# A change to a kernel

A Trainium2 kernel in Tile. Each change is traced through the code before it is run; then its result is given, and at the end why.

## The inputs

From the reference program:

~~~python
D_MODEL = 1024
BATCH = 1
SEQ = 512
DEPTH = 2
N_MIXERS = 2
N_RET = (DEPTH + 1) // 2
N_FOX = DEPTH // 2
D_PLE = 256
D_FF = 2816
EPS = 1e-6
RET_DK = 256
RET_HEADS = D_MODEL // RET_DK
RET_DV = 2 * RET_DK
RET_CHUNK = 128
ROPE_BASE = 10000.0
RET_IN = RET_HEADS * (2 * RET_DK + 2 * RET_DV)
FOX_DH = 64
FOX_HEADS = D_MODEL // FOX_DH
FOX_BLOCK = 128
FOX_IN = 3 * FOX_HEADS * FOX_DH + FOX_HEADS
kernel_name = "hybrid_retention_forgetting_attention_macaron"
_drawn_inputs = setup_inputs
def setup_inputs(seed: int = 0) -> dict:
    key = jax.random.key(seed)
    ks = jax.random.split(key, 14)
    f32 = jnp.float32
    nrm = lambda k, shape, fan: jax.random.normal(k, shape, f32) * (fan ** -0.5)
    return {
        "x": jax.random.normal(ks[0], (BATCH, SEQ, D_MODEL), f32),
        "p": jax.random.normal(ks[1], (DEPTH, BATCH, SEQ, D_PLE), f32),
        "norm_w": 1.0 + 0.02 * jax.random.normal(ks[2], (DEPTH, 4, D_MODEL), f32),
        "ffn_w_in": nrm(ks[3], (DEPTH, 2, D_MODEL, 2 * D_FF), D_MODEL),
        "ffn_w_out": nrm(ks[4], (DEPTH, 2, D_FF, D_MODEL), D_FF),
        "ret_w_in": nrm(ks[5], (N_RET, D_MODEL, RET_IN), D_MODEL),
        "ret_gn_w": 1.0 + 0.02 * jax.random.normal(ks[6], (N_RET, RET_HEADS, RET_DV), f32),
        "ret_w_out": nrm(ks[7], (N_RET, RET_HEADS * RET_DV, D_MODEL), RET_HEADS * RET_DV),
        "fox_w_in": nrm(ks[8], (N_FOX, D_MODEL, FOX_IN), D_MODEL),
        "fox_b_f": jax.random.uniform(ks[9], (N_FOX, FOX_HEADS), f32, 1.0, 4.0),
        "fox_w_out": nrm(ks[10], (N_FOX, D_MODEL, D_MODEL), D_MODEL),
        "ple_w_proj": nrm(ks[11], (DEPTH, D_PLE, D_MODEL), D_PLE),
        "ple_w_gate": nrm(ks[12], (DEPTH, D_MODEL, D_MODEL), D_MODEL),
        "final_norm_w": 1.0 + 0.02 * jax.random.normal(ks[13], (D_MODEL,), f32),
    }
def setup_inputs(seed=0):
    import zlib
    import numpy as np
    out = dict(_drawn_inputs(seed))
    spreads = {}
    factors = {}
    for name, (base, spread) in spreads.items():
        noise = np.random.default_rng([zlib.crc32(name.encode()), seed]).standard_normal(out[name].shape)
        drawn = base * np.exp(spread * noise) if base else spread * noise
        out[name] = __import__('jax').numpy.asarray(drawn.astype(out[name].dtype))
    for name, factor in factors.items():
        out[name] = (out[name] * factor).astype(out[name].dtype)
    return out
~~~

## The kernel

This version passes the check below.

~~~python
import math
from contextlib import ExitStack
import numpy as np
import concourse.bass as bass
import concourse.tile as tile
from concourse import mybir
from concourse._compat import with_exitstack
from concourse.masks import make_identity
F32 = mybir.dt.float32
F32R = mybir.dt.float32r
AF = mybir.ActivationFunctionType
ALU = mybir.AluOpType
AX = mybir.AxisListType
P = 128
S = 512
D = 1024
KB = D // P
NT = S // P
DFF = 2816
NF = DFF // P
EPS = 1e-6
RH = 4
FH = 16
LOOKAHEAD = 3
KEPT = 6
class Weights:
    def __init__(self, nc, raw_pool, split_pool):
        self.nc, self.raw_pool, self.split_pool = nc, raw_pool, split_pool
        self.plan, self.ready, self.used = [], [], 0
        self.low = nc.vector
        self.limit = None
    def emit(self, upto):
        nc = self.nc
        while len(self.ready) < min(upto, self.limit):
            src = self.plan[len(self.ready)]
            n = src.shape[1]
            raw = self.raw_pool.tile([P, 1024], F32, name="wraw")
            hi = self.split_pool.tile([P, 1024], F32R, name="whi")
            lo = self.split_pool.tile([P, 1024], F32R, name="wlo")
            nc.sync.dma_start(out=raw[:, :n], in_=src)
            nc.scalar.copy(hi[:, :n], raw[:, :n])
            self.low.tensor_tensor(
                out=lo[:, :n], in0=raw[:, :n], in1=hi[:, :n].bitcast(F32), op=ALU.subtract
            )
            self.ready.append((hi, lo))
    def emit_parts(self, count, width):
        nc = self.nc
        tiles = [
            (
                self.raw_pool.tile([P, 1024], F32, name="wraw"),
                self.split_pool.tile([P, 1024], F32R, name="whi"),
                self.split_pool.tile([P, 1024], F32R, name="wlo"),
            )
            for _ in range(count)
        ]
        for c in range(0, 1024, width):
            cs = slice(c, c + width)
            for src, (raw, hi, lo) in zip(self.plan, tiles):
                nc.sync.dma_start(out=raw[:, cs], in_=src[:, cs])
                nc.vector.tensor_copy(hi[:, cs], raw[:, cs])
                nc.vector.tensor_tensor(
                    out=lo[:, cs], in0=raw[:, cs], in1=hi[:, cs].bitcast(F32), op=ALU.subtract
                )
            yield
        self.ready += [(hi, lo) for _, hi, lo in tiles]
    def take(self, src):
        assert self.plan[self.used] is src
        self.emit(self.used + 1 + LOOKAHEAD)
        self.used += 1
        return self.ready[self.used - 1]
@with_exitstack
def trunk(ctx, tc, a):
    nc = tc.nc
    ctx.enter_context(tc.manual_schedule(engines={mybir.EngineType.PE}))
    const = ctx.enter_context(tc.tile_pool(name="const", bufs=1))
    hpool = ctx.enter_context(tc.tile_pool(name="hpool", bufs=1))
    hnpool = ctx.enter_context(tc.tile_pool(name="hnpool", bufs=KB))
    wraw = ctx.enter_context(tc.tile_pool(name="wraw", bufs=3))
    wsplit = ctx.enter_context(tc.tile_pool(name="wsplit", bufs=LOOKAHEAD + 1))
    tmp = ctx.enter_context(tc.tile_pool(name="tmp", bufs=7))
    stat = ctx.enter_context(tc.tile_pool(name="stat", bufs=1))
    psum = ctx.enter_context(tc.tile_pool(name="psum", bufs=8, space=bass.MemoryType.PSUM))
    dram = ctx.enter_context(tc.tile_pool(name="dram", bufs=1, space=bass.MemoryType.DRAM))
    W = Weights(nc, wraw, wsplit)
    ffn_src = []
    for i in range(4):
        ins = [(a["ffn_w_in"][i, m], a["ffn_w_in"][i, NF + m]) for m in range(NF)]
        outs = [
            [a["ffn_w_out"][i, m][:, k0 * P : k1 * P] for k0, k1 in ((0, 8), (8, 16), (16, 22))]
            for m in range(KB)
        ]
        ffn_src.append((ins, outs))
    ret_qk = [[a["ret_qk"][c] for c in (2 * h, 2 * h + 1, 8 + 2 * h, 9 + 2 * h)] for h in range(RH)]
    ret_v = [[a["ret_v"][h][:, c * 1024 : (c + 1) * 1024] for c in range(4)] for h in range(RH)]
    ret_g = [[a["ret_g"][4 * h + c] for c in range(4)] for h in range(RH)]
    ret_o = [[a["ret_o"][h, c] for c in range(4)] for h in range(RH)]
    fox_qk = [[a["fox_qk"][8 + p], a["fox_qk"][p]] for p in range(8)]
    fox_v = [[a["fox_v"][h][:, c * 1024 : (c + 1) * 1024] for c in range(4)] for h in range(2)]
    fox_o = [[a["fox_o"][h, c] for c in range(4)] for h in range(2)]
    ple_g = [[a["ple_gate"][l, m] for m in range(KB)] for l in range(2)]
    ple_p = [[a["ple_proj"][l, c] for c in range(2)] for l in range(2)]
    def plan_ffn(i):
        for g, u in ffn_src[i][0]:
            W.plan += [g, u]
        for cs in ffn_src[i][1]:
            W.plan += cs
    def plan_ple(l):
        for m in range(KB):
            if m % 4 == 0:
                W.plan.append(ple_p[l][m // 4])
            W.plan.append(ple_g[l][m])
    plan_ffn(0)
    for h in range(RH):
        W.plan += ret_qk[h] + ret_v[h]
        if 0 < h < RH - 1:
            W.plan += ret_o[h - 1]
        W.plan += ret_g[h]
    W.plan += ret_o[RH - 2] + ret_o[RH - 1]
    plan_ffn(1)
    plan_ple(0)
    plan_ffn(2)
    W.plan.append(a["fox_f"])
    W.plan += fox_v[0]
    for p in range(8):
        W.plan += fox_qk[p]
        if p == 5:
            W.plan += fox_v[1]
    W.plan += fox_o[0] + fox_o[1]
    plan_ffn(3)
    plan_ple(1)
    W.limit = len(W.plan) - KEPT
    h = [hpool.tile([P, S], F32, name=f"h{b}") for b in range(KB)]
    small = const.tile([P, 89], F32, name="small")
    nc.scalar.dma_start(out=small, in_=a["small"])
    nw = lambda n: small[:, n * 8 : n * 8 + 8]
    fw = small[:, 64:72]
    gnw = small[:, 72:88]
    bf = small[0:FH, 88:89]
    xv = a["xT"].rearrange("(b p) t -> b p t", p=P)
    for b in range(KB):
        nc.scalar.dma_start(out=h[b], in_=xv[b])
    ones = const.tile([P, P], F32, name="ones")
    nc.vector.memset(ones, 1.0)
    ones_r = const.tile([P, P], F32R, name="ones_r")
    nc.vector.memset(ones_r.bitcast(F32), 1.0)
    ident = const.tile([P, P], F32, name="ident")
    make_identity(nc, ident)
    def bank():
        return psum.tile([P, S], F32, name="bank")
    def temp(dtype=F32):
        return tmp.tile([P, S], dtype, name="tmp")
    def split(src, hi, lo, scale=None):
        if scale is None:
            nc.scalar.copy(hi, src)
            nc.vector.tensor_tensor(out=lo, in0=src, in1=hi.bitcast(F32), op=ALU.subtract)
        else:
            nc.scalar.activation(hi, src, AF.Identity, scale=scale)
            nc.vector.scalar_tensor_tensor(
                out=lo, in0=src, scalar=scale, in1=hi.bitcast(F32), op0=ALU.mult, op1=ALU.subtract
            )
    def mm3(out, wh, wl, xh, xl, first, last):
        nc.tensor.matmul(out, wh, xh, start=first, stop=False)
        nc.tensor.matmul(out, wh, xl, start=False, stop=False)
        nc.tensor.matmul(out, wl, xh, start=False, stop=last)
    def over_features(acc):
        hi, lo = temp(F32R), temp(F32R)
        split(acc, hi, lo)
        total = bank()
        nc.tensor.matmul(total, ones_r, hi, start=True, stop=False)
        nc.tensor.matmul(total, ones_r, lo, start=False, stop=True)
        return total
    class Norm:
        def __init__(self, gain):
            self.gain, self.hi, self.lo, self.acc = gain, [], [], None
        def halves(self, b):
            hi = hnpool.tile([P, S], F32R, name="hnhi")
            lo = hnpool.tile([P, S], F32R, name="hnlo")
            split(h[b], hi, lo, self.gain[:, b : b + 1])
            self.hi.append(hi)
            self.lo.append(lo)
        def square(self, b, ts_=slice(0, S)):
            if self.acc is None:
                self.acc = stat.tile([P, S], F32, name="acc")
            if b == 0:
                nc.scalar.activation(self.acc[:, ts_], h[b][:, ts_], AF.Square)
            else:
                sq = temp()[:, ts_]
                nc.scalar.activation(sq, h[b][:, ts_], AF.Square)
                nc.gpsimd.tensor_tensor(out=self.acc[:, ts_], in0=self.acc[:, ts_], in1=sq, op=ALU.add)
        def block(self, b):
            self.halves(b)
            self.square(b)
        def rows(self):
            self.r = stat.tile([P, S], F32, name="rows")
            rsqrt(self.r, over_features(self.acc), 1.0 / D)
            return self.r
        def columns(self):
            total = bank()
            for j in range(NT):
                nc.tensor.matmul(
                    total[:, 2 * j : 2 * j + 2], self.acc[:, j * P : (j + 1) * P], ones[:, 0:2],
                    start=True, stop=True,
                )
            self.c = stat.tile([P, NT], F32, name="cols")
            rsqrt(self.c, total[:, 0 : 2 * NT : 2], 1.0 / D, cols=True)
            return self.c
    def rsqrt(out, src, scale, cols=False):
        if cols:
            n = out.shape[1]
            v, t = (stat.tile([P, n], F32, name=x)[:, :] for x in ("cv", "ct"))
        else:
            v, t = temp(), temp()
        nc.vector.tensor_scalar(out=v, in0=src, scalar1=scale, scalar2=EPS, op0=ALU.mult, op1=ALU.add)
        nc.scalar.activation(t, v, AF.Sqrt)
        nc.vector.reciprocal(out, t)
        nc.vector.tensor_tensor(out=t, in0=out, in1=out, op=ALU.mult)
        nc.vector.tensor_tensor(out=t, in0=t, in1=v, op=ALU.mult)
        nc.vector.tensor_scalar(out=t, in0=t, scalar1=-0.5, scalar2=1.5, op0=ALU.mult, op1=ALU.add)
        nc.vector.tensor_tensor(out=out, in0=out, in1=t, op=ALU.mult)
    def proj(src, n):
        wh, wl = W.take(src)
        o = bank()
        for k in range(KB):
            ks = slice(k * P, (k + 1) * P)
            mm3(o, wh[:, ks], wl[:, ks], n.hi[k], n.lo[k], k == 0, k == KB - 1)
        return o
    def ffn(i, n, nxt):
        ins, outs = ffn_src[i]
        with tc.tile_pool(name=f"ffn{i}", bufs=NF, reuse_waits="tile") as pool:
            ahi, alo = [], []
            def finish(g, u):
                sg = temp()
                nc.vector.tensor_tensor(out=sg, in0=g, in1=n.r, op=ALU.mult)
                nc.scalar.activation(sg, sg, AF.Silu)
                nc.vector.tensor_tensor(out=sg, in0=u, in1=sg, op=ALU.mult)
                hi = pool.tile([P, S], F32R, name="ahi")
                lo = pool.tile([P, S], F32R, name="alo")
                split(sg, hi, lo)
                ahi.append(hi)
                alo.append(lo)
            held = None
            for m, (gs, us) in enumerate(ins):
                if i == 0 and m == 0:
                    (gh, gl), (uh, ul) = W.take(gs), W.take(us)
                    g, u = bank(), bank()
                    for k in range(KB):
                        ks = slice(k * P, (k + 1) * P)
                        mm3(g, gh[:, ks], gl[:, ks], n.hi[k], n.lo[k], k == 0, k == KB - 1)
                        mm3(u, uh[:, ks], ul[:, ks], n.hi[k], n.lo[k], k == 0, k == KB - 1)
                else:
                    g = proj(gs, n)
                    u = proj(us, n)
                if m == 0:
                    n.rows()
                else:
                    finish(*held)
                held = (g, u)
            finish(*held)
            for m, cs in enumerate(outs):
                o = bank()
                k = 0
                for c in cs:
                    wh, wl = W.take(c)
                    for j in range(c.shape[1] // P):
                        js = slice(j * P, (j + 1) * P)
                        mm3(o, wh[:, js], wl[:, js], ahi[k], alo[k], k == 0, k == NF - 1)
                        k += 1
                t1 = temp()
                nc.vector.scalar_tensor_tensor(
                    out=t1, in0=o, scalar=0.5, in1=n.r, op0=ALU.mult, op1=ALU.mult
                )
                nc.vector.tensor_tensor(out=h[m], in0=h[m], in1=t1, op=ALU.add)
                nxt.block(m)
    def out_part(srcs, yhi, ylo, nxt, chunks=range(4)):
        for c in chunks:
            wh, wl = W.take(srcs[c])
            for j in range(2):
                m = 2 * c + j
                o = bank()
                for k in range(4):
                    ks = slice((4 * j + k) * P, (4 * j + k + 1) * P)
                    mm3(o, wh[:, ks], wl[:, ks], yhi[k], ylo[k], k == 0, k == 3)
                nc.vector.tensor_tensor(out=h[m], in0=o, in1=h[m], op=ALU.add)
                if nxt is not None:
                    nxt.block(m)
    def v_part(srcs, n):
        os = [bank() for _ in range(NT)]
        for c in range(4):
            wh, wl = W.take(srcs[c])
            for j in range(2):
                k = 2 * c + j
                js = slice(j * S, (j + 1) * S)
                for t in range(NT):
                    ts_ = slice(t * P, (t + 1) * P)
                    xh, xl = n.hi[k][:, ts_], n.lo[k][:, ts_]
                    nc.tensor.matmul(os[t], xh, wh[:, js], start=k == 0, stop=False)
                    nc.tensor.matmul(os[t], xh, wl[:, js], start=False, stop=False)
                    nc.tensor.matmul(os[t], xl, wh[:, js], start=False, stop=k == KB - 1)
        return os
    def retention(n, nxt):
        with tc.tile_pool(name="ret", bufs=1, reuse_waits="tile") as pool:
            cs = pool.tile([P, S], F32, name="cos")
            sn = pool.tile([P, S], F32, name="sin")
            nc.sync.dma_start(out=cs, in_=a["rot"][0])
            nc.sync.dma_start(out=sn, in_=a["rot"][1])
            rk2 = pool.tile([P, NT], F32, name="rk2")
            def rotate(x1, x2):
                out = []
                for s, (p, q, op) in enumerate(((cs, sn, ALU.subtract), (sn, cs, ALU.add))):
                    t1, t2 = temp(), temp()
                    nc.vector.tensor_tensor(out=t1, in0=x1, in1=p, op=ALU.mult)
                    nc.vector.tensor_tensor(out=t2, in0=x2, in1=q, op=ALU.mult)
                    nc.vector.tensor_tensor(out=t1, in0=t1, in1=t2, op=op)
                    hi = pool.tile([P, S], F32R, name="qkhi", bufs=4)
                    lo = pool.tile([P, S], F32R, name="qklo", bufs=4)
                    split(t1, hi, lo)
                    out.append((hi, lo))
                return out
            def squares(os):
                acc = None
                for d in range(4):
                    sq = temp()
                    nc.scalar.activation(sq, os[d], AF.Square)
                    if acc is None:
                        acc = sq
                    else:
                        nc.gpsimd.tensor_tensor(out=acc, in0=acc, in1=sq, op=ALU.add)
                return acc
            def head_scale(acc):
                total = over_features(acc)
                r2 = temp()
                nc.vector.tensor_tensor(out=r2, in0=total, in1=n.r, op=ALU.mult)
                nc.vector.tensor_tensor(out=r2, in0=r2, in1=n.r, op=ALU.mult)
                rn = pool.tile([P, S], F32, name="rn")
                rsqrt(rn, r2, 1.0 / S)
                nc.vector.tensor_tensor(out=rn, in0=rn, in1=n.r, op=ALU.mult)
                return rn
            y = None
            for hd in range(RH):
                dk = pool.tile([P, S], F32, name="decay", bufs=2)
                nc.sync.dma_start(out=dk, in_=a["decay"][hd])
                q1 = proj(ret_qk[hd][0], n)
                q2 = proj(ret_qk[hd][1], n)
                if hd == 0:
                    n.rows()
                    n.columns()
                    nc.vector.tensor_tensor(out=rk2, in0=n.c, in1=n.c, op=ALU.mult)
                q = rotate(q1, q2)
                k1 = proj(ret_qk[hd][2], n)
                k2 = proj(ret_qk[hd][3], n)
                kk = rotate(k1, k2)
                vs = v_part(ret_v[hd], n)
                v = []
                for t in range(NT):
                    hi = pool.tile([P, S], F32R, name="vhi", bufs=NT)
                    lo = pool.tile([P, S], F32R, name="vlo", bufs=NT)
                    split(vs[t], hi, lo)
                    v.append((hi, lo))
                u = []
                for j in range(NT):
                    w = S - j * P
                    s = bank()
                    for b in range(2):
                        ks, qs = slice(j * P, (j + 1) * P), slice(j * P, S)
                        mm3(s[:, :w], kk[b][0][:, ks], kk[b][1][:, ks], q[b][0][:, qs], q[b][1][:, qs],
                            b == 0, b == 1)
                    t1 = temp()
                    nc.vector.scalar_tensor_tensor(
                        out=t1[:, :w], in0=s[:, :w], scalar=rk2[:, j : j + 1], in1=dk[:, :w],
                        op0=ALU.mult, op1=ALU.mult,
                    )
                    hi = pool.tile([P, w], F32R, name=f"uhi{j}")
                    lo = pool.tile([P, w], F32R, name=f"ulo{j}")
                    split(t1[:, :w], hi, lo)
                    u.append((hi, lo))
                sg = []
                def gate(c):
                    g = proj(ret_g[hd][c], n)
                    t1 = temp()
                    nc.vector.tensor_tensor(out=t1, in0=g, in1=n.r, op=ALU.mult)
                    s_ = pool.tile([P, S], F32, name="sg", bufs=4)
                    nc.scalar.activation(s_, t1, AF.Silu)
                    sg.append(s_)
                early = 0 if 0 < hd < RH - 1 else 2
                if not early:
                    out_part(ret_o[hd - 1], y[0], y[1], None)
                for c in range(early):
                    gate(c)
                os = []
                for d in range(4):
                    o = bank()
                    ds_ = slice(d * P, (d + 1) * P)
                    for j in range(NT):
                        mm3(o[:, j * P : S], v[j][0][:, ds_], v[j][1][:, ds_], u[j][0], u[j][1],
                            j == 0, j == NT - 1)
                    os.append(o)
                acc = squares(os)
                gate(early)
                rn = head_scale(acc)
                for c in range(early + 1, 4):
                    gate(c)
                if hd == RH - 1:
                    out_part(ret_o[hd - 1], y[0], y[1], None)
                y = ([], [])
                for d in range(4):
                    t1 = temp()
                    nc.vector.scalar_tensor_tensor(
                        out=t1, in0=os[d], scalar=gnw[:, 4 * hd + d : 4 * hd + d + 1], in1=rn,
                        op0=ALU.mult, op1=ALU.mult,
                    )
                    nc.vector.tensor_tensor(out=t1, in0=t1, in1=sg[d], op=ALU.mult)
                    hi = pool.tile([P, S], F32R, name="yhi", bufs=8)
                    lo = pool.tile([P, S], F32R, name="ylo", bufs=8)
                    split(t1, hi, lo)
                    y[0].append(hi)
                    y[1].append(lo)
            out_part(ret_o[RH - 1], y[0], y[1], nxt)
    def forgetting(n, nxt):
        H = 64
        with tc.tile_pool(name="fox", bufs=1, reuse_waits="tile") as pool:
            cdram = dram.tile([FH, S], F32, name="cdram")
            W.low = nc.gpsimd
            fz = proj(a["fox_f"], n)
            n.rows()
            n.columns()
            z, e, u_, l, t_ = (temp()[0:FH] for _ in range(5))
            nc.vector.tensor_tensor(out=z, in0=fz[0:FH], in1=n.r[0:FH], op=ALU.mult)
            nc.scalar.activation(e, z, AF.Abs, bias=bf)
            nc.scalar.activation(e, e, AF.Exp, scale=-1.0)
            nc.vector.tensor_scalar(out=u_, in0=e, scalar1=1.0, scalar2=None, op0=ALU.add)
            nc.scalar.activation(l, u_, AF.Ln)
            nc.vector.tensor_scalar(out=t_, in0=u_, scalar1=-1.0, scalar2=None, op0=ALU.add)
            nc.vector.tensor_tensor(out=e, in0=e, in1=t_, op=ALU.subtract)
            nc.vector.reciprocal(u_, u_)
            nc.vector.tensor_tensor(out=e, in0=e, in1=u_, op=ALU.mult)
            nc.vector.tensor_tensor(out=l, in0=l, in1=e, op=ALU.add)
            nc.vector.tensor_scalar(out=z, in0=z, scalar1=bf, scalar2=0.0, op0=ALU.add, op1=ALU.min)
            cur, new = temp()[0:FH], temp()[0:FH]
            nc.vector.tensor_tensor(out=cur, in0=z, in1=l, op=ALU.subtract)
            d = 1
            while d < S:
                nc.scalar.copy(new[:, 0:d], cur[:, 0:d])
                nc.vector.tensor_tensor(out=new[:, d:S], in0=cur[:, d:S], in1=cur[:, 0 : S - d], op=ALU.add)
                cur, new = new, cur
                d *= 2
            nc.sync.dma_start(out=cdram, in_=cur)
            def v_block(half):
                vs = v_part(fox_v[half], n)
                out = []
                for t in range(NT):
                    vt = pool.tile([P, 8, 2, H], F32R, name="vt", bufs=NT)
                    split(vs[t].rearrange("p (h d) -> p h d", h=8), vt[:, :, 0, :], vt[:, :, 1, :], n.c[:, t : t + 1])
                    out.append(vt)
                return out
            own = [slice(0, H), slice(H, P)]
            def k_part(p):
                o = proj(fox_qk[p][0], n)
                t1 = temp()
                nc.vector.tensor_tensor(out=t1, in0=o, in1=n.r, op=ALU.mult)
                klo = pool.tile([P, S], F32R, name="klo")
                khi = []
                for e in range(2):
                    kh = pool.tile([P, S], F32R, name=f"khi{e}")
                    nc.scalar.copy(kh[own[e]], t1[own[e]])
                    nc.scalar.copy(kh[own[1 - e]], t1[own[e]])
                    nc.vector.tensor_tensor(
                        out=klo[own[e]], in0=t1[own[e]], in1=kh[own[e]].bitcast(F32), op=ALU.subtract
                    )
                    khi.append(kh)
                return khi, klo
            def q_part(p):
                o = proj(fox_qk[p][1], n)
                t1 = temp()
                nc.vector.scalar_tensor_tensor(
                    out=t1, in0=o, scalar=H ** -0.5, in1=n.r, op0=ALU.mult, op1=ALU.mult
                )
                out = []
                for e in range(2):
                    q = pool.tile([P, S], F32R, name=f"q{e}")
                    nc.scalar.copy(q[own[e]], t1[own[e]])
                    nc.vector.tensor_tensor(
                        out=q[own[1 - e]], in0=t1[own[e]], in1=q[own[e]].bitcast(F32), op=ALU.subtract
                    )
                    out.append(q)
                return out
            def scores(p, q, k):
                khi, klo = k
                shared = bank()
                ps = []
                for e in range(2):
                    cb = pool.tile([P, S], F32, name="cb", bufs=2)
                    cm = pool.tile([P, S], F32, name="cm", bufs=2)
                    nc.sync.dma_start(out=cb, in_=cdram[2 * p + e : 2 * p + e + 1, :].to_broadcast([P, S]))
                    nc.gpsimd.affine_select(
                        out=cm.rearrange("p (i k) -> p i k", i=NT), in_=cb.rearrange("p (i k) -> p i k", i=NT),
                        compare_op=ALU.is_ge, fill=3.0e38, base=0, pattern=[[0, NT], [-1, P]],
                        channel_multiplier=1,
                    )
                    st = pool.tile([P, 5 * NT], F32, name=f"sm{e}")
                    two, one = bank(), bank()
                    where = {
                        0: two[:, 0:P], 1: shared[:, 2 * P * e : 2 * P * (e + 1)], 2: two[:, P:S], 3: one
                    }
                    for i in (0, 2, 1, 3):
                        w = (i + 1) * P
                        qs = slice(i * P, w)
                        nc.tensor.matmul(where[i], q[e][:, qs], khi[e][:, :w], start=True, stop=False)
                        nc.tensor.matmul(where[i], q[e][own[e], qs], klo[own[e], :w], start=False, stop=True)
                    mine = [None] * NT
                    for i in (0, 2, 1, 3):
                        w, b = (i + 1) * P, i * P
                        col = lambda c: st[:, c * NT + i : c * NT + i + 1]
                        t1 = pool.tile([P, w], F32, name=f"p{e}{i}")
                        s = where[i]
                        if i > 0:
                            nc.vector.tensor_tensor_reduce(
                                out=t1[:, :b], in0=s[:, :b], in1=cb[:, :b], scale=1.0, scalar=-3.0e38,
                                op0=ALU.subtract, op1=ALU.max, accum_out=col(0),
                            )
                        nc.vector.tensor_tensor_reduce(
                            out=t1[:, b:], in0=s[:, b:], in1=cm[:, b:w], scale=1.0,
                            scalar=col(0) if i > 0 else -3.0e38,
                            op0=ALU.subtract, op1=ALU.max, accum_out=col(1),
                        )
                        nc.vector.tensor_scalar(out=col(2), in0=col(1), scalar1=-1.0, scalar2=None, op0=ALU.mult)
                        nc.scalar.activation(t1, t1, AF.Exp, bias=col(2), accum_out=col(3))
                        nc.vector.reciprocal(col(4), col(3))
                        nc.vector.tensor_scalar(out=t1, in0=t1, scalar1=col(4), scalar2=None, op0=ALU.mult)
                        mine[i] = t1
                    ps.append(mine)
                return ps
            def turn(e, ps):
                at = {0: 0, 1: S, 3: S + 3 * P, 2: 2 * S}
                hi = pool.tile([P, 10 * P], F32R, name=f"thi{e}")
                lo = pool.tile([P, 10 * P], F32R, name=f"tlo{e}")
                for js in ((0,), (1, 3), (2,)):
                    o = bank()
                    c = 0
                    for j in js:
                        for i in range(j, NT):
                            nc.tensor.transpose(o[:, c : c + P], ps[i][:, j * P : (j + 1) * P], ident)
                            c += P
                    ts_ = slice(at[js[0]], at[js[0]] + c)
                    split(o[:, :c], hi[:, ts_], lo[:, ts_])
                return [(hi[:, at[j] : at[j] + S - j * P], lo[:, at[j] : at[j] + S - j * P]) for j in range(NT)]
            def attend(p, e, v, pt, y):
                o = bank()
                hd = 2 * (p % 4) + e
                for j in range(NT):
                    vt = v[j][:, hd, :, :].rearrange("p a d -> p (a d)")
                    nc.tensor.matmul(o[:, j * P : S], vt, pt[j][0], start=j == 0, stop=False)
                    nc.tensor.matmul(o[:, j * P : S], vt, pt[j][1], start=False, stop=j == NT - 1)
                t1 = temp()
                nc.scalar.copy(t1[0:H], o[H:P])
                nc.vector.tensor_tensor(out=y[own[e]], in0=o[0:H], in1=t1[0:H], op=ALU.add)
            yhi, ylo = [], []
            def split_y(y):
                hi = pool.tile([P, S], F32R, name="ohi", bufs=7)
                lo = pool.tile([P, S], F32R, name="olo", bufs=7)
                split(y, hi, lo)
                yhi.append(hi)
                ylo.append(lo)
            v = v_block(0)
            k = k_part(0)
            q = q_part(0)
            sm = scores(0, q, k)
            old = None
            for p in range(8):
                y = temp() if old else None
                last = p == 7
                if last:
                    out_part(fox_o[0], yhi[0:4], ylo[0:4], None, range(1))
                else:
                    k = k_part(p + 1)
                if old:
                    attend(p - 1, 0, v, old[0], y)
                new = [turn(0, sm[0])]
                if last:
                    out_part(fox_o[0], yhi[0:4], ylo[0:4], None, range(1, 2))
                else:
                    q = q_part(p + 1)
                if old:
                    attend(p - 1, 1, v, old[1], y)
                    split_y(y)
                if p == 4:
                    v = v_block(1)
                new.append(turn(1, sm[1]))
                if not last:
                    sm = scores(p + 1, q, k)
                old = new
            out_part(fox_o[0], yhi[0:4], ylo[0:4], None, range(2, 4))
            y = temp()
            for e in range(2):
                attend(7, e, v, old[e], y)
            split_y(y)
            W.low = nc.vector
            out_part(fox_o[1], yhi[4:8], ylo[4:8], nxt)
    def ple(l, n, nxt, parts=1):
        w = S // parts
        with ExitStack() as pools:
            pool = pools.enter_context(tc.tile_pool(name=f"ple{l}", bufs=1, reuse_waits="tile"))
            if parts > 1:
                W.emit(W.limit)
                W.split_pool = pools.enter_context(tc.tile_pool(name="wkept", bufs=KEPT, reuse_waits="tile"))
                W.limit = len(W.plan)
            phi, plo = [], []
            pv = a["pT"][l].rearrange("(b p) t -> b p t", p=P)
            for b in range(2):
                t1 = temp()
                nc.sync.dma_start(out=t1, in_=pv[b])
                hi = pool.tile([P, S], F32R, name=f"phi{b}")
                lo = pool.tile([P, S], F32R, name=f"plo{b}")
                split(t1, hi, lo)
                phi.append(hi)
                plo.append(lo)
            ws = {}
            def weights(src):
                if id(src) not in ws:
                    ws[id(src)] = W.take(src)
                return ws[id(src)]
            for part in range(parts):
                ts_ = slice(part * w, (part + 1) * w)
                def finish(m, g, o):
                    t1, t2 = temp()[:, :w], temp()[:, :w]
                    nc.vector.tensor_tensor(out=t1, in0=g, in1=n.r[:, ts_], op=ALU.mult)
                    nc.scalar.activation(t1, t1, AF.Sigmoid)
                    nc.vector.tensor_tensor(out=t2, in0=o, in1=t1, op=ALU.mult)
                    nc.vector.tensor_tensor(out=h[m][:, ts_], in0=h[m][:, ts_], in1=t2, op=ALU.add)
                    if parts == 1:
                        nxt.block(m)
                    else:
                        nxt.square(m, ts_)
                held = None
                for m in range(KB):
                    wp = weights(ple_p[l][m // 4])
                    wh, wl = weights(ple_g[l][m])
                    both = bank() if parts > 1 else None
                    g = both[:, :w] if parts > 1 else bank()
                    for k in range(KB):
                        ks = slice(k * P, (k + 1) * P)
                        mm3(g, wh[:, ks], wl[:, ks], n.hi[k][:, ts_], n.lo[k][:, ts_], k == 0, k == KB - 1)
                    o = both[:, w:] if parts > 1 else bank()
                    for k in range(2):
                        ks = slice(((m % 4) * 2 + k) * P, ((m % 4) * 2 + k + 1) * P)
                        mm3(o, wp[0][:, ks], wp[1][:, ks], phi[k][:, ts_], plo[k][:, ts_], k == 0, k == 1)
                    if m == 0 and part == 0:
                        n.rows()
                    if held:
                        finish(*held)
                    if m == 1 and part > 0:
                        store(nxt, slice(ts_.start - w, ts_.start))
                    held = (m, g, o)
                finish(*held)
            if parts > 1:
                store(nxt, ts_)
    def store(n, ts_):
        w = ts_.stop - ts_.start
        nb = w // P
        total = bank()
        for j in range(nb):
            nc.tensor.matmul(
                total[:, 2 * j : 2 * j + 2], n.acc[:, ts_.start + j * P : ts_.start + (j + 1) * P], ones[:, 0:2],
                start=True, stop=True,
            )
        r = stat.tile([P, nb], F32, name="last")
        rsqrt(r, total[:, 0 : 2 * nb : 2], 1.0 / D, cols=True)
        diag = temp()[:, :w]
        nc.vector.tensor_tensor(
            out=diag.rearrange("p (j t) -> p j t", j=nb), in0=ident.unsqueeze(1).to_broadcast([P, nb, P]),
            in1=r.unsqueeze(2).to_broadcast([P, nb, P]), op=ALU.mult,
        )
        rows = bank()
        nc.tensor.matmul(rows[:, :w], ones, diag, start=True, stop=True)
        ov = a["outT"].rearrange("(b p) t -> b p t", p=P)
        for b in range(KB):
            o = temp()[:, :w]
            nc.vector.scalar_tensor_tensor(
                out=o, in0=h[b][:, ts_], scalar=fw[:, b : b + 1], in1=rows[:, :w], op0=ALU.mult, op1=ALU.mult
            )
            nc.sync.dma_start(out=ov[b][:, ts_], in_=o)
    norms = [Norm(nw(i)) for i in range(8)] + [Norm(fw)]
    first = W.emit_parts(2, 2 * P)
    for b in range(KB):
        if b % 2 == 0:
            next(first)
        norms[0].halves(b)
    for _ in first:
        pass
    for b in range(KB):
        norms[0].square(b)
    ffn(0, norms[0], norms[1])
    retention(norms[1], norms[2])
    ffn(1, norms[2], norms[3])
    ple(0, norms[3], norms[4])
    ffn(2, norms[4], norms[5])
    forgetting(norms[5], norms[6])
    ffn(3, norms[6], norms[7])
    ple(1, norms[7], norms[8], parts=2)
def _constants():
    half = 128
    inv = (np.float32(10000.0) ** (-np.arange(half, dtype=np.float32) / np.float32(half))).astype(np.float32)
    ang = (np.arange(S, dtype=np.float32)[None, :] * inv[:, None]).astype(np.float32).astype(np.float64)
    rot = np.stack([np.cos(ang), np.sin(ang)]).astype(np.float32)
    lg = np.log1p(-np.exp2(-5.0 - np.arange(RH)))
    d = np.arange(S)[None, :] - np.arange(P)[:, None]
    decay = np.where(d[None] >= 0, np.exp(lg[:, None, None] * np.maximum(d, 0)[None]), 0.0) / 16.0
    return rot, decay.astype(np.float32)
def _layout(x, p, norm_w, ffn_w_in, ffn_w_out, ret_w_in, ret_gn_w, ret_w_out,
            fox_w_in, fox_b_f, fox_w_out, ple_w_proj, ple_w_gate, final_norm_w):
    c = np.ascontiguousarray
    def tiles(w):
        k, m = w.shape
        return w.reshape(k // P, P, m // P, P).transpose(2, 1, 0, 3).reshape(m // P, P, k)
    def wide(w):
        m = w.shape[1]
        return w.reshape(KB, P, m // S, S).transpose(2, 1, 0, 3).reshape(m // S, P, KB * S)
    def outp(w):
        k = w.shape[0]
        return w.reshape(k // S, 4, P, 4, 2, P).transpose(0, 3, 2, 4, 1, 5).reshape(k // S, 4, P, 1024)
    small = np.concatenate(
        [
            norm_w.reshape(8, KB, P).transpose(2, 0, 1).reshape(P, 64),
            final_norm_w.reshape(KB, P).T,
            ret_gn_w.reshape(16, P).T,
            np.concatenate([fox_b_f.reshape(FH, 1), fox_b_f.reshape(FH, 1).repeat(7, 0).reshape(-1, 1)[:P - FH]]),
        ],
        axis=1,
    )
    wi, wo = ffn_w_in.reshape(4, D, 2 * DFF), ffn_w_out.reshape(4, DFF, D)
    rw, fx = ret_w_in[0], fox_w_in[0]
    rot, decay = _constants()
    return {
        "xT": c(x[0].T),
        "pT": c(p[:, 0].transpose(0, 2, 1)),
        "small": c(small),
        "rot": rot,
        "decay": decay,
        "ffn_w_in": np.stack([tiles(wi[i]) for i in range(4)]),
        "ffn_w_out": np.stack([tiles(wo[i]) for i in range(4)]),
        "ret_qk": c(tiles(rw[:, :2048])),
        "ret_v": c(wide(rw[:, 2048:4096])),
        "ret_g": c(tiles(rw[:, 4096:])),
        "ret_o": c(outp(ret_w_out[0])),
        "fox_qk": c(tiles(fx[:, :2048])),
        "fox_v": c(wide(fx[:, 2048:3072])),
        "fox_f": c(np.tile(fx[:, 3072:], 8).reshape(KB, P, P).transpose(1, 0, 2).reshape(P, KB * P)),
        "fox_o": c(outp(fox_w_out[0])),
        "ple_gate": np.stack([tiles(ple_w_gate[i]) for i in range(2)]),
        "ple_proj": np.stack(
            [
                ple_w_proj[i].reshape(2, P, 2, 4, P).transpose(2, 1, 3, 0, 4).reshape(2, P, 1024)
                for i in range(2)
            ]
        ),
    }
def kernel(**inputs):
    import concourse.bacc as bacc
    from concourse.bass_utils import run_bass_kernel_spmd
    arrays = _layout(**{k: np.asarray(v) for k, v in inputs.items()})
    nc = bacc.Bacc("TRN2", target_bir_lowering=False, num_devices=1)
    aps = {
        k: nc.dram_tensor(f"in_{k}", v.shape, mybir.dt.from_np(v.dtype), kind="ExternalInput").ap()
        for k, v in arrays.items()
    }
    aps["outT"] = nc.dram_tensor("outT", (D, S), F32, kind="ExternalOutput").ap()
    with tile.TileContext(nc) as tc:
        trunk(tc, aps)
    r = run_bass_kernel_spmd(nc, [{f"in_{k}": v for k, v in arrays.items()}], core_ids=[0])
    return np.ascontiguousarray(r.results[0]["outT"].T).reshape(1, S, D)
~~~

## The check

Each version is built for the chip and then run in the instruction-level simulator with its race detector on. The run must end, and the outputs must be finite and agree with the reference within bounds. A version can fail by a data race, a semaphore race, a deadlock, NaN or inf, wrong values, a read of memory that it has not written, or a refusal by the build. The simulator fills memory that was never written with NaN and refuses most reads of bytes that still belong to an earlier tile. Tile gives a tile its slot at its first write; tiles of one tag take their slots in the order in which the code first writes them, while other ready work may be reordered; a deadlock over slots is found when the kernel is built.

## Change 1, to the kernel above

~~~diff
--- before.py
+++ after.py
@@ -395,9 +395,10 @@
                             j == 0, j == NT - 1)
                     os.append(o)
                 acc = squares(os)
-                gate(early)
+                for c in range(early, early + 2):
+                    gate(c)
                 rn = head_scale(acc)
-                for c in range(early + 1, 4):
+                for c in range(early + 2, 4):
                     gate(c)
                 if hd == RH - 1:
                     out_part(ret_o[hd - 1], y[0], y[1], None)
@@ -485,7 +486,16 @@
                 return out
             def scores(p, q, k):
                 khi, klo = k
-                shared = bank()
+                where = []
+                for e in range(2):
+                    two, one, three = bank(), bank(), bank()
+                    at = {0: two[:, 0:P], 2: two[:, P:S], 1: one[:, : 2 * P], 3: three}
+                    for i in (0, 2, 1, 3):
+                        w = (i + 1) * P
+                        qs = slice(i * P, w)
+                        nc.tensor.matmul(at[i], q[e][:, qs], khi[e][:, :w], start=True, stop=False)
+                        nc.tensor.matmul(at[i], q[e][own[e], qs], klo[own[e], :w], start=False, stop=True)
+                    where.append(at)
                 ps = []
                 for e in range(2):
                     cb = pool.tile([P, S], F32, name="cb", bufs=2)
@@ -497,21 +507,12 @@
                         channel_multiplier=1,
                     )
                     st = pool.tile([P, 5 * NT], F32, name=f"sm{e}")
-                    two, one = bank(), bank()
-                    where = {
-                        0: two[:, 0:P], 1: shared[:, 2 * P * e : 2 * P * (e + 1)], 2: two[:, P:S], 3: one
-                    }
-                    for i in (0, 2, 1, 3):
-                        w = (i + 1) * P
-                        qs = slice(i * P, w)
-                        nc.tensor.matmul(where[i], q[e][:, qs], khi[e][:, :w], start=True, stop=False)
-                        nc.tensor.matmul(where[i], q[e][own[e], qs], klo[own[e], :w], start=False, stop=True)
                     mine = [None] * NT
                     for i in (0, 2, 1, 3):
                         w, b = (i + 1) * P, i * P
                         col = lambda c: st[:, c * NT + i : c * NT + i + 1]
                         t1 = pool.tile([P, w], F32, name=f"p{e}{i}")
-                        s = where[i]
+                        s = where[e][i]
                         if i > 0:
                             nc.vector.tensor_tensor_reduce(
                                 out=t1[:, :b], in0=s[:, :b], in1=cb[:, :b], scale=1.0, scalar=-3.0e38,
~~~

### Trace

1. The hunks.
- Hunk 1 (`retention`): two gates instead of one are issued between `squares(os)` and `head_scale(acc)`, and the later loop starts at `early + 2`. Touches tag `bank` (8 slots), tag `tmp` (7 slots), tag `sg` (4 slots), the `W.take` order.
- Hunk 2 (`scores`): `shared` is removed. All score matmuls of both heads move to the front, with three banks per head (`two`, `one`, `three`), six in place of five.
- Hunk 3: the per-head allocation and matmuls are removed from the softmax loop.
- Hunk 3 also: `s = where[e][i]` replaces `where[i]`.

2. Weight order. Does `assert self.plan[self.used] is src` still hold? For hd = 0 and 3, `early = 2`: gates 0 and 1 early, then 2 and 3, then `range(4, 4)` is empty. For hd = 1 and 2, `early = 0`: gates 0, 1, `head_scale`, gates 2, 3. The order of `ret_g[hd][c]` stays 0 to 3, and `head_scale` takes no weight. `sg` receives four entries in order for four slots.

3. PSUM in retention. The four `os` banks stay live until the `y` loop. For hd = 0: `os` 4, gate 2 one bank, gate 3 one bank, `total` one bank, 7 in all. A gate bank is released after `tensor_tensor(out=t1, in0=g, in1=n.r)`, which needs only `n.r` and a `tmp` slot. For hd = 1: 4 + gates 0, 1 + `total` = 7, then gates 2 and 3, which make the eighth and ninth allocation counted from `os[0]`. For hd = 3, two gates plus `total` plus eight `out_part` banks follow `os`. The passing code already makes eleven allocations there while `os` is live; slots likely come from a free pool and not from a strict ring. At most four banks are pinned; the others drain through VectorE reads of operands already produced.

4. `tmp` slots in retention. Does the longer life of `acc` exhaust 7 slots? `squares` allocates four `sq`; the first is `acc`, the other three are released after the GpSimd add. Then gate `t1` twice, each released after Silu. Then `hi, lo` in `over_features`, where `split(acc, hi, lo)` is the last read of `acc`. Counted from `acc` as number 1: sq 2 to 4, gate 5 and 6, `hi` 7, `lo` 8. In a strict ring `lo` would want the slot of `acc` while reading it. The passing code holds `y = temp()` in the `forgetting` loop only across few allocations, but step 3 takes free-pool allocation as likely for the same allocator on `bank`. With a free pool, at the write of `lo` only `acc` and `hi` are pinned; sq 2 to 4 are freed by `nc.gpsimd.tensor_tensor(out=acc, in0=acc, in1=sq)`, which waits on no later tile. A slot is available.

5. Can the gate `t1` block? It is written after `acc` and the three `sq`. Its release needs the Silu into `s_`, tag `sg`, whose slots belong to the previous head's `sg` tiles until that head's `y` loop reads them. That loop comes earlier in the code and depends on nothing in this head. No cycle forms.

6. Shapes in `scores`. i = 0: w = 128, `two[:, 0:128]`. i = 2: w = 384, `two[:, 128:512]`, 384 columns. i = 1: w = 256, `one[:, :256]`. i = 3: w = 512, `three`. Each matches `khi[e][:, :w]`. The readers take `s[:, :b]` and `s[:, b:]`; for i = 1 these are columns 0:128 and 128:256, against `cm[:, 128:256]`. Columns 256:512 of `one` are never written and never read.

7. Accumulation bits. In `two`, group 0 runs `start=True` then `stop=True` before group 2 starts. The Trainium skill, page "PSUM — Partial Sum Buffer", states that a first matmul clears the written-bits of the bank, not the data, so group 0's finished sum survives group 2's start. Group 2's second matmul adds where its first set the bits. `one` and `three` hold one group each.

8. TensorE neighbours. The second matmul of each pair contracts over 64 partitions, `own[e]`: rows 0:64 for e = 0, rows 64:128 for e = 1. The same skill page warns that writes from different row tiles into one bank collide. After the change, head 0 and head 1 write disjoint banks; the old `shared` bank that both used is gone. The last matmul of e = 0 writes its `three`, and the next one writes e = 1's `two`. The pair of a full-height and a half-height matmul into one output is kept with the same operands, and within one bank only one `own[e]` appears.

9. Bank pressure in `forgetting`. TensorE runs in program order under `manual_schedule`. Before `scores(p + 1)` the banks are those of `k_part`, `attend`, `turn` (three each), `q_part`, and at p = 4 four from `v_block(1)`. All their readers precede `scores` in the code. Do any of them wait on something after the score matmuls? `turn(1, ...)` splits into `thi1`, freed by `attend(p - 1, 1)`, earlier. `v_block(1)` splits into `vt`, freed after `attend(3, 1)`, earlier. So six banks become free, and 6 ≤ 8.

10. Release of the six banks. Each is read by `tensor_tensor_reduce` into `p{e}{i}`, a one-slot tag. The old tile is read by the transposes of `turn(0, sm[0])` and `turn(1, sm[1])`, both issued before `scores(p + 1)` on TensorE. `cb` and `cm` have two slots for two heads, freed by the previous call's reduces. First call, p = 0: `cdram` is written by `dma_start(out=cdram, in_=cur)` before it. Last call, p + 1 = 7: the following `out_part` takes two banks, the two spare ones or freed ones. In a middle trip, `k_part` and `attend` take the two spare banks and `turn(0)` waits for the head-0 softmax, which frees three banks on its way. No reader waits on a later TensorE instruction.

11. Operand lifetimes. `q{e}`, `khi{e}`, `klo` have one slot; their only readers are the moved matmuls, still issued before the next `k_part` and `q_part`. `col` is unaffected. No semaphores are written by hand, so the removed block carries no manual wait; dependences follow the tiles. SBUF use does not grow.

12. Weighing. The arithmetic is unchanged and every read region is written first. The riskiest point is the eighth `tmp` allocation, `lo` in `over_features`, written while `acc` is live; it is closed by the release of the three `sq` tiles after `nc.gpsimd.tensor_tensor(out=acc, in0=acc, in1=sq, op=ALU.add)`. Next is the six-bank burst, closed in steps 9 and 10. The version is expected to pass, with a slot deadlock as the remaining risk.

Verdict before the run: it passes the check (chance of passing: 80 in 100).

### Result

The version passed the check.

## Why change 1 passed

A near version failed with a data race:

~~~text
PsumBankConflict: PSUM bank conflict (core 0): PE WRITE(bank_11000) and the earlier PE WRITE(bank_11000) both use PSUM bank 2, partitions 0-31, and nothing orders them: the earlier instruction is PE instruction #7020 and engine PE is only synchronized with PE instructions through #7012. PSUM collision: two Tensor Engine matmuls from different row tiles (stationary operands at SBUF partitions 0 and 64, tiling mode 64x128) write the same PSUM bank quadrant (partitions 0-127 and 0-127) without ordering. The PE array runs different row tiles of one tiling mode concurrently; on trn2 this is NRT error 1004 (PSUM_COLLISION) at 4 or more fp32 columns per matmul and silently wrong sums at 1-2 columns [cut]
~~~

From that version to this one:

~~~diff
--- before.py
+++ after.py
@@ -487,14 +487,14 @@
             def scores(p, q, k):
                 khi, klo = k
-                shared, two, one = bank(), [bank(), bank()], [bank(), bank()]
-                where = [
-                    {0: two[e][:, 0:P], 1: shared[:, 2 * P * e : 2 * P * (e + 1)], 2: two[e][:, P:S], 3: one[e]}
-                    for e in range(2)
-                ]
-                for e, i in ((0, 0), (0, 2), (0, 3), (0, 1), (1, 1), (1, 0), (1, 2), (1, 3)):
-                    w = (i + 1) * P
-                    qs = slice(i * P, w)
-                    nc.tensor.matmul(where[e][i], q[e][:, qs], khi[e][:, :w], start=True, stop=False)
-                    nc.tensor.matmul(where[e][i], q[e][own[e], qs], klo[own[e], :w], start=False, stop=True)
+                where = []
+                for e in range(2):
+                    two, one, three = bank(), bank(), bank()
+                    at = {0: two[:, 0:P], 2: two[:, P:S], 1: one[:, : 2 * P], 3: three}
+                    for i in (0, 2, 1, 3):
+                        w = (i + 1) * P
+                        qs = slice(i * P, w)
+                        nc.tensor.matmul(at[i], q[e][:, qs], khi[e][:, :w], start=True, stop=False)
+                        nc.tensor.matmul(at[i], q[e][own[e], qs], klo[own[e], :w], start=False, stop=True)
+                    where.append(at)
                 ps = []
                 for e in range(2):
@@ -509,5 +509,5 @@
                     st = pool.tile([P, 5 * NT], F32, name=f"sm{e}")
                     mine = [None] * NT
-                    for i in (0, 2, 3, 1) if e == 0 else (1, 0, 2, 3):
+                    for i in (0, 2, 1, 3):
                         w, b = (i + 1) * P, i * P
                         col = lambda c: st[:, c * NT + i : c * NT + i + 1]
~~~

The place most open to a fault is `scores`, where the matmuls of both heads now all stand before the first softmax read; their order on TensorE is the old one. The second matmul of each pair takes `q[e][own[e], qs]` and `klo[own[e], :w]`: partitions 0:64 for e = 0, 64:128 for e = 1, two different row tiles. The rule comes from the Trainium skill, page "PSUM — Partial Sum Buffer", and the message agrees: different row tiles of one tiling mode must not write one bank quadrant unsynchronised.

The line that keeps it right is `two, one, three = bank(), bank(), bank()` inside `for e in range(2)`. Each head owns its three banks, so the half-height matmuls write each bank tile from one row tile only.

The near version kept `shared` and issued `(0, 1), (1, 1)` in sequence, both writing `shared[:, 2 * P * e : 2 * P * (e + 1)]`. The message names operands at partitions 0 and 64, so the pair is likely those two half-height matmuls.

The original kernel also has `shared`. There three groups, `(0, 3)`, `(1, 0)` and `(1, 2)`, lie between `(0, 1)` and `(1, 1)`, and head 0's softmax reads of `shared` stand in the code before head 1's matmuls. Accesses of one bank tile by two engines are put in order, so the `(1, 1)` write likely waits for VectorE's read and through it for head 0's matmuls; no run shown isolates this. Six banks of 8 suffice, since earlier banks are released by readers that precede `scores`. The chip was not run.

The trace in hindsight. Step 8 decided it: "head 0 and head 1 write disjoint banks". The last step did not rank this as the riskiest access; it named `lo` in `over_features` and the six-bank burst.

Step 4 is right in "across few allocations". After `y = temp()`, up to `split_y(y)`, four more temps are taken: `k_part`, `attend`, `q_part`, `attend`. That is five of 7 slots and shows nothing about a ring, so the argument rested on step 3.

Step 3's eleven recounts correctly for hd = 3: two gates, `total`, eight `out_part` banks. Steps 3 and 4 inferred free-pool allocation from the passing code; the build finding no deadlock settles that doubt for `tmp` and `bank`.

Step 11 is false in "their only readers are the moved matmuls": `khi{e}` and `q{e}` are also read by the VectorE subtracts in `k_part` and `q_part`. Those reads come before the matmuls, so its conclusion stands.

To carry over. When matmuls that contract over different partition halves (`own[0]`, `own[1]`) are moved next to each other on TensorE, check that no PSUM bank tile is written from both halves without a wait or an explicit drain between the writes, even at disjoint columns.
